# A change to a kernel

A Trainium2 kernel in Tile for eight cores. Each change is traced through the code before it is run; then its result is given, and at the end why.

## The inputs

From the reference program:

~~~python
D_MODEL = 1024
BATCH = 1
SEQ = 1024
DEPTH = 1
CHUNK = 64
Q_BLOCK = 128
N_HEADS_ATTN = 8
HEAD_DIM = 64
V_HEAD_DIM = 2 * HEAD_DIM
QK_WIDTH = N_HEADS_ATTN * 2 * HEAD_DIM
ATTN_WIDTH = N_HEADS_ATTN * V_HEAD_DIM
POOL_WINDOWS = (2, 4, 8, 16)
N_POOL_GROUPS = len(POOL_WINDOWS)
POOL_WIDTH = D_MODEL
POOL_GROUP_WIDTH = POOL_WIDTH // N_POOL_GROUPS
N_BRANCHES = 2
IN_WIDTH = 2 * QK_WIDTH + ATTN_WIDTH + POOL_WIDTH + N_BRANCHES * D_MODEL
D_FF = 4 * D_MODEL
NUM_BUCKETS = 32
MAX_DISTANCE = 128
NORM_EPS = 1e-6
SUBLN_EPS = 1e-5
NEG_INF = -1e30
kernel_name = "chunk_causal_diffattn_pool_gated_hybrid"
_drawn_inputs = setup_float32
def setup_float32(seed: int = 0) -> dict:
    key = jax.random.key(0)
    ks = jax.random.split(key, 20)
    f32 = jnp.float32
    nrm = lambda k, shape, s: jax.random.normal(k, shape, f32) * s
    return {
        "x": nrm(ks[0], (BATCH, SEQ, D_MODEL), 1.0),
        "ln_mix_g": 1.0 + nrm(ks[1], (DEPTH, D_MODEL), 0.02),
        "w_in": nrm(ks[2], (DEPTH, D_MODEL, IN_WIDTH), D_MODEL ** -0.5),
        "rel_bias_table": nrm(ks[3], (NUM_BUCKETS, N_HEADS_ATTN), 0.5),
        "lambda_q1": nrm(ks[4], (DEPTH, HEAD_DIM), 0.1),
        "lambda_k1": nrm(ks[5], (DEPTH, HEAD_DIM), 0.1),
        "lambda_q2": nrm(ks[6], (DEPTH, HEAD_DIM), 0.1),
        "lambda_k2": nrm(ks[7], (DEPTH, HEAD_DIM), 0.1),
        "subln_g": 1.0 + nrm(ks[8], (DEPTH, V_HEAD_DIM), 0.02),
        "w_proj_attn": nrm(ks[9], (DEPTH, ATTN_WIDTH, D_MODEL), ATTN_WIDTH ** -0.5),
        "w_pool_grp": nrm(ks[10], (DEPTH, N_POOL_GROUPS, POOL_GROUP_WIDTH, POOL_GROUP_WIDTH), POOL_GROUP_WIDTH ** -0.5),
        "pool_scale": 1.0 + nrm(ks[11], (DEPTH, POOL_WIDTH), 0.02),
        "w_proj_pool": nrm(ks[12], (DEPTH, POOL_WIDTH, D_MODEL), POOL_WIDTH ** -0.5),
        "w_out": nrm(ks[13], (DEPTH, D_MODEL, D_MODEL), D_MODEL ** -0.5),
        "ln_mlp_g": 1.0 + nrm(ks[14], (DEPTH, D_MODEL), 0.02),
        "w_mlp_up": nrm(ks[15], (DEPTH, D_MODEL, D_FF), D_MODEL ** -0.5),
        "w_mlp_down": nrm(ks[16], (DEPTH, D_FF, D_MODEL), D_FF ** -0.5),
        "ln_final_g": 1.0 + nrm(ks[17], (D_MODEL,), 0.02),
    }
def setup_float32(seed=0):
    import zlib
    import numpy as np
    out = dict(_drawn_inputs(seed))
    spreads = {}
    factors = {'ln_mix_g': 2.938,
     'lambda_k1': 4.504,
     'lambda_q2': 4.8,
     'subln_g': 53.491,
     'pool_scale': 17.472,
     'ln_mlp_g': 10.74,
     'ln_final_g': 8.198}
    for name, (base, spread) in spreads.items():
        noise = np.random.default_rng([zlib.crc32(name.encode()), seed]).standard_normal(out[name].shape)
        drawn = base * np.exp(spread * noise) if base else spread * noise
        out[name] = __import__('jax').numpy.asarray(drawn.astype(out[name].dtype))
    for name, factor in factors.items():
        out[name] = (out[name] * factor).astype(out[name].dtype)
    return out
def setup_inputs():
    return {k: jnp.asarray(v).astype(jnp.bfloat16) for k, v in setup_float32(0).items()}
~~~

## The kernel

This version passes the check below.

~~~python
import math
import numpy as np
import ml_dtypes
from concourse import mybir, bass
from concourse.libnrt import PhysicalAddress, get_dma_mask_from_physical, logical_to_physical_core_id
from concourse.kernels.custom_comms.operand import DstId, remote_transfer
BF = mybir.dt.bfloat16
F32 = mybir.dt.float32
ALU = mybir.AluOpType
ACTF = mybir.ActivationFunctionType
AX = mybir.AxisListType
GR = [list(range(8))]
P = 128
EPS = 1e-6
SUB_EPS = 1e-5
LAM_INIT = 0.8 - 0.6 * math.exp(-0.3 * 0)
def input_shard_spec():
    c = ("core_a", "core_b", "hbm")
    return {"rel_bias_table": (None, c)}
def _bucket(rel):
    nb, max_exact = 16, 8
    out = []
    for r in rel:
        n = abs(int(r))
        b = nb if r > 0 else 0
        if n < max_exact:
            out.append(b + n)
        else:
            v = np.log(np.float32(n) / np.float32(max_exact)) / np.float32(math.log(128 / max_exact)) * np.float32(nb - max_exact)
            out.append(b + min(max_exact + int(np.float32(v)), nb - 1))
    return out
def _onehot():
    rel = [n - 255 for n in range(384)]
    m = np.zeros((32, 384), np.float32)
    for n, b in enumerate(_bucket(rel)):
        m[b, n] += 1.0
        m[15, n] -= 1.0
    return m
def _band():
    t = np.zeros((8, 128, 4, 128), np.float32)
    tp, tt = np.meshgrid(np.arange(128), np.arange(128), indexing="ij")
    eye = np.eye(128, dtype=np.float32)
    for c in range(8):
        w = (2, 4, 8, 16)[c // 2]
        inside = (tt - tp >= 0) & (tt - tp < w)
        t[c, :, 0] = inside / w - eye
        t[c, :, 1] = (tt + 128 - tp < w) / w
        first = inside / np.minimum(tt + 1, w) - eye
        hi = first.astype(ml_dtypes.bfloat16).astype(np.float32)
        t[c, :, 2] = hi
        t[c, :, 3] = first - hi
    return t.reshape(8 * 128, 512).astype(ml_dtypes.bfloat16)
def _cores(arm):
    lg = arm.logical
    me = lg % 8
    node4 = arm.node_id_4 & 1
    phys = [logical_to_physical_core_id(lg - me + r, node4, trn_type="TRN2") for r in range(8)]
    return me, phys
def _a2a(tc, cc, sem, src, dst, ranks=range(8), wait=True):
    for arm in tc.SwitchCoreId([mybir.EngineType.Pool], n=256):
        me, phys = _cores(arm)
        masks = {r: get_dma_mask_from_physical(phys[me], phys[r]) for r in ranks}
        taken, tr = 0, []
        for r in sorted(ranks, key=lambda r: bin(masks[r]).count("1")):
            free = masks[r] & ~taken
            eng = [e for e in range(16) if free >> e & 1][:2]
            m = sum(1 << e for e in eng)
            taken |= m
            pa = PhysicalAddress.from_phys(phys[r])
            tr.append(remote_transfer(dst_ids=[DstId(rid=pa.rid, pnc=pa.pnc)], dma_engine_mask=m,
                                      remote_sem=cc.sems[sem].sem, src=src(r), dst=dst[:, me, :]))
        cc.remote_dma_fused(tr, local_sem=cc.sems[-1])
    if wait:
        cc.wait_inc(cc.sems[sem], 16, acquire=[dst[:]])
def _send0(tc, cc, src, dst):
    for arm in tc.SwitchCoreId([mybir.EngineType.Pool], n=256):
        me, phys = _cores(arm)
        m = get_dma_mask_from_physical(phys[me], phys[0])
        eng = [e for e in range(16) if m >> e & 1][:8]
        pa = PhysicalAddress.from_phys(phys[0])
        cc.remote_dma_fused([remote_transfer(dst_ids=[DstId(rid=pa.rid, pnc=pa.pnc)],
                                             dma_engine_mask=sum(1 << e for e in eng),
                                             remote_sem=cc.sems[me].sem, src=src, dst=dst(me))],
                            local_sem=cc.sems[-1])
def _recv0(tc, cc, waits):
    for arm in tc.SwitchCoreId([mybir.EngineType.Pool], n=256):
        me, _ = _cores(arm)
        if me == 0:
            for r, tiles in waits:
                cc.wait_inc(cc.sems[r], 40, acquire=tiles)
def kernel(tc, ins, outs):
    nc = tc.nc
    out = outs[0]
    V, S, G, T, SP = nc.vector, nc.scalar, nc.gpsimd, nc.tensor, nc.sync
    ident_d = nc.inline_tensor(np.eye(128).astype(ml_dtypes.bfloat16), name="c_ident")
    flip_d = nc.inline_tensor(np.ascontiguousarray(np.eye(128)[::-1]).astype(ml_dtypes.bfloat16), name="c_flip")
    oh_d = nc.inline_tensor(_onehot().astype(ml_dtypes.bfloat16), name="c_onehot")
    band_d = nc.inline_tensor(_band(), name="c_band")
    x_d = ins["x"][0]
    win_d = ins["w_in"][0].rearrange("(k p) (s c) -> p k s c", p=P, s=6)
    with tc.sbuf_pool(name="keep", bufs=1) as kp, \
         tc.sbuf_pool(name="wts", bufs=13) as wp, \
         tc.sbuf_pool(name="work", bufs=2) as wk, \
         tc.sbuf_pool(name="small", bufs=4) as sp4, \
         tc.psum_pool(name="ps", bufs=2) as pp, \
         nc.allow_non_contiguous_dma(reason="small strided loads"), \
         nc.allow_low_precision(reason="bf16 operands"), \
         tc.manual_schedule():
        early = tc.sbuf_pool(name="early", bufs=1, side="right")
        ep = early.__enter__()
        xt = [ep.tile([P, 1024], BF, name=f"x{i}") for i in range(8)]
        win = [ep.tile([P, 8, P], BF, name=f"win{s}") for s in range(4)]
        wg = ep.tile([P, 8, 256], BF, name="wg")
        ident = kp.tile([P, P], BF, name="ident")
        flip = kp.tile([P, P], BF, name="flip")
        tmp = [wk.tile([P, 8, P], BF, name="aT") for _ in range(2)]
        rows = tmp[0][0:24, 0, :]
        gfr = tmp[1][0:1, :, :].rearrange("o k p -> o (k p)")
        gall = kp.tile([P, 24], BF, name="gall")
        gallf = kp.tile([P, 24], F32, name="gallf")
        g1, psc, gm = gall[:, 0:8], gall[:, 8:16], gall[:, 16:24]
        g1f, gmf = gallf[:, 0:8], gallf[:, 16:24]
        onesr = tmp[0][0:1, 1, :]
        V.memset(onesr, 1.0)
        tab = kp.tile([32, 1], BF, name="tab")
        oh = ep.tile([32, 384], BF, name="oh")
        for i in range(4):
            SP.dma_start(out=xt[i][:], in_=x_d[i * P:(i + 1) * P, :])
        G.dma_start(out=ident[:], in_=ident_d[:, :])
        G.dma_start(out=tab[:], in_=ins["rel_bias_table"][:, :])
        G.dma_start(out=oh[:], in_=oh_d[:, :])
        G.dma_start(out=flip[:], in_=flip_d[:, :])
        for j, n in enumerate(("ln_mix_g", "pool_scale", "ln_mlp_g")):
            SP.dma_start(out=rows[8 * j:8 * j + 8, :], in_=ins[n][0].rearrange("(k p) -> k p", p=P))
        SP.dma_start(out=gfr, in_=ins["ln_final_g"][:].rearrange("(o c) -> o c", o=1))
        pid = SP.partition_id()
        for s in range(3):
            SP.dma_start(out=win[s][:], in_=win_d[:, :, s, bass.ds(pid * P, P)])
        lamv = ep.tile([P, 4, 64], BF, name="lamv")
        for i, n in enumerate(("lambda_q1", "lambda_k1", "lambda_q2", "lambda_k2")):
            SP.dma_start(out=xt[i + 4][:], in_=x_d[(i + 4) * P:(i + 5) * P, :])
            SP.dma_start(out=lamv[:, i, :], in_=ins[n][0].partition_broadcast(P))
        SP.dma_start(out=win[3][:], in_=win_d[:, :, 3, bass.ds(pid * P, P)])
        warm = wk.tile([P, 1024], BF, name="at")
        V.memset(warm[:], 0.0)
        one = kp.tile([P, 1], F32, name="one")
        V.memset(one[:], 1.0)
        S.activation(out=one[:], in_=one[:], func=ACTF.Exp)
        def heat(n, cols=512):
            wps = pp.tile([P, 512], F32, name="mm")
            for _ in range(n):
                T.matmul(out=wps[:, :cols], lhsT=warm[:, 0:P], rhs=warm[:, :cols], start=True, stop=True)
        heat(12)
        bsb = kp.tile([1, 384], BF, name="bsb")
        hank = kp.tile([P, 256], BF, name="hank")
        bv = bsb[0:1, :]
        hsrc = bass.AP(tensor=bv.tensor, offset=bv.offset, ap=[[bv.ap[0][0], 1], [1, P], [1, 256]])
        def ld_hank():
            bps = pp.tile([P, 384], F32, name="mm")
            T.matmul(out=bps[0:1, :], lhsT=tab[:], rhs=oh[:], start=True, stop=True)
            S.copy(out=bsb[:], in_=bps[0:1, :])
            SP.dma_start(out=hank[:], in_=hsrc)
        mhalf = kp.tile([P, 2], F32, name="mhalf")
        V.memset(mhalf[:], -0.5)
        qz = ep.tile([P, 2, 1024], BF, name="qz")
        V.memset(qz[64:128, 0, :], 0.0)
        V.memset(qz[0:64, 1, :], 0.0)
        hT = ep.tile([P, 8, 1024], BF, name="hT")
        kT = ep.tile([P, 1024], BF, name="kT")
        vt = ep.tile([P, 8, P], BF, name="vt")
        ut = ep.tile([P, 8, P], BF, name="ut")
        ssq = kp.tile([P, 8, 2], F32, name="ssq")
        ms = kp.tile([P, 8], F32, name="ms")
        rs = kp.tile([P, 8], F32, name="rs")
        sqa = wk.tile([P, 1024], BF, name="p0")
        sqv = wk.tile([P, 1024], BF, name="p1")
        def stats(i):
            S.activation(out=sqa[:, 0:512], in_=xt[i][:, 0:512], func=ACTF.Square, scale=1.0 / 32, accum_out=ssq[:, i, 0:1])
            V.scalar_tensor_tensor(out=sqv[:, 0:512], in0=xt[i][:, 512:1024], scalar=1.0 / 1024, in1=xt[i][:, 512:1024], op0=ALU.mult, op1=ALU.mult, accum_out=ssq[:, i, 1:2])
        def rstd(i):
            V.scalar_tensor_tensor(out=ms[:, i:i + 1], in0=ssq[:, i, 0:1], scalar=EPS, in1=ssq[:, i, 1:2], op0=ALU.add, op1=ALU.add)
            G.tensor_tensor(out=rs[:, i:i + 1], in0=ms[:, i:i + 1], in1=mhalf[:, 0:1], op=ALU.pow)
        def scale_x(i):
            V.tensor_scalar(out=xt[i][:], in0=xt[i][:], scalar1=rs[:, i:i + 1], scalar2=None, op0=ALU.mult)
        def trans(i, act):
            tp = pp.tile([P, 8, P], BF, name="S" if i == 3 else "tp")
            for k in range(8):
                T.transpose(out=tp[:, k, :], in_=xt[i][:, k * P:(k + 1) * P], identity=ident[:])
            if act:
                S.copy(out=hT[:, :, i * P:(i + 1) * P], in_=tp[:])
            else:
                V.tensor_copy(out=hT[:, :, i * P:(i + 1) * P], in_=tp[:])
        def fold(eng, w, c, k0=0, k1=8):
            eng.tensor_tensor(out=w[:, k0:k1, :], in0=w[:, k0:k1, :], in1=g1[:, k0:k1].unsqueeze(2).to_broadcast([P, k1 - k0, c]), op=ALU.mult)
        def pj(w, n):
            ps = pp.tile([P, 512], F32, name="mm")
            for k in range(8):
                T.matmul(out=ps[:], lhsT=w[:, k, :], rhs=hT[:, k, n * 512:(n + 1) * 512], start=(k == 0), stop=(k == 7))
            return ps
        def pj_q(n):
            sl = slice(n * 512, (n + 1) * 512)
            ps = pp.tile([P, 512], F32, name="mm")
            for t0 in (0, 256):
                for k in range(8):
                    T.matmul(out=ps[:, t0:t0 + 256], lhsT=win[0][:, k, :], rhs=hT[:, k, t0:t0 + 256], start=(k == 0), stop=(k == 7))
            S.mul(out=qz[0:64, 0, sl], in_=ps[0:64, :], mul=0.125)
            S.mul(out=qz[64:128, 1, sl], in_=ps[64:128, :], mul=0.125)
        def pj_k(n):
            ps = pj(win[1], n)
            S.copy(out=kT[:, n * 512:(n + 1) * 512], in_=ps[:])
        def pj_tok(w, dst, n):
            ps = pp.tile([P, 4, P], F32, name="S")
            for b in range(4):
                t0 = (n * 4 + b) * P
                for k in range(8):
                    T.matmul(out=ps[:, b, :], lhsT=hT[:, k, t0:t0 + P], rhs=w[:, k, :], start=(k == 0), stop=(k == 7))
            S.copy(out=dst[:, n * 4:(n + 1) * 4, :], in_=ps[:])
        stats(0)
        rstd(0)
        stats(1)
        rstd(1)
        scale_x(0)
        stats(2)
        rstd(2)
        scale_x(1)
        stats(3)
        tpg = pp.tile([P, 24], BF, name="tp")
        T.transpose(out=tpg[:], in_=rows, identity=ident[0:24, 0:24])
        S.copy(out=gall[:], in_=tpg[:])
        S.copy(out=gallf[:], in_=tpg[:])
        trans(0, True)
        heat(1)
        rstd(3)
        scale_x(2)
        trans(1, True)
        scale_x(3)
        fold(G, win[0], P, 0, 4)
        for k in range(4, 8):
            S.mul(out=win[0][:, k, :], in_=win[0][:, k, :], mul=g1f[:, k:k + 1])
        gf = kp.tile([P, 1024], BF, name="gf")
        gps = pp.tile([P, 1024], F32, name="S")
        for h in range(2):
            T.matmul(out=gps[:, h * 512:(h + 1) * 512], lhsT=onesr, rhs=gfr[:, h * 512:(h + 1) * 512], start=True, stop=True)
        trans(2, False)
        trans(3, False)
        ld_hank()
        S.copy(out=gf[:], in_=gps[:])
        gsub = kp.tile([P, 1], BF, name="gsub")
        SP.dma_start(out=gsub[:], in_=ins["subln_g"][0].rearrange("(p o) -> p o", o=1))
        SP.dma_start(out=wg[:], in_=ins["w_in"][0].rearrange("(k p) c -> p k c", p=P)[:, :, bass.ds(pid * 256 + 4096, 256)])
        band = ep.tile([P, 4, P], BF, name="band")
        SP.dma_start(out=band[:], in_=band_d[bass.ds(pid * P, P), :].rearrange("p (a t) -> p a t", a=4))
        wgrp = kp.tile([P, 4, 2, 256], BF, name="wgrp")
        SP.dma_start(out=wgrp[:], in_=ins["w_pool_grp"][0].rearrange("g (h p) d -> p g h d", p=P))
        xo = kp.tile([P, 1024], BF, name="xo")
        SP.dma_start(out=xo[:], in_=x_d[bass.ds(7 * P - pid * P, P), :])
        def ld_cols(ap, j):
            return ap.rearrange("(k p) c -> p k c", p=P)[:, :, j * 512:(j + 1) * 512], [8, 512]
        def ld_rows(ap, j):
            return ap.rearrange("(k p) c -> p k c", p=P)[:, j * 4:(j + 1) * 4, :], [4, 1024]
        views = ([ld_cols(ins["w_proj_pool"][0], j) for j in range(2)] + [ld_cols(ins["w_proj_attn"][0], j) for j in range(2)]
                 + [ld_cols(ins["w_out"][0], j) for j in range(2)] + [ld_cols(ins["w_mlp_up"][0], j) for j in range(8)]
                 + [ld_rows(ins["w_mlp_down"][0], j) for j in range(8)])
        big = []
        issued = [0]
        def load(upto):
            first = issued[0]
            for j in range(first, int(2 * upto)):
                view, shape = views[j // 2]
                if j % 2 == 0:
                    big.append(wp.tile([P] + shape, BF, name="big"))
                t, k0, k1 = big[j // 2], (j % 2) * shape[0] // 2, (j % 2 + 1) * shape[0] // 2
                if first and j == first:
                    G.memset(t[:, k0, 0:2], 0.0)
                SP.dma_start(out=t[:, k0:k1, :], in_=view[:, k0:k1, :])
            issued[0] = int(2 * upto)
        load(6.5)
        fold(G, win[1], P, 0, 4)
        fold(V, win[1], P, 4, 8)
        fold(G, win[2], P)
        for i in (4, 5):
            stats(i)
            rstd(i)
        pj_q(0)
        scale_x(4)
        stats(6)
        scale_x(5)
        rstd(6)
        stats(7)
        rstd(7)
        lt = ep.tile([P, 64], F32, name="lt")
        ls = kp.tile([P, 2], F32, name="ls")
        for j in range(2):
            V.scalar_tensor_tensor(out=lt[:], in0=lamv[:, 2 * j, :], scalar=1.0, in1=lamv[:, 2 * j + 1, :], op0=ALU.mult, op1=ALU.mult, accum_out=ls[:, j:j + 1])
        V.memset(hank[64:128, 192:256], -1e30)
        pj_k(0)
        scale_x(6)
        scale_x(7)
        le = kp.tile([P, 2], F32, name="le")
        S.activation(out=le[:], in_=ls[:], func=ACTF.Exp)
        pj_tok(win[2], vt, 0)
        fold(G, win[3], P, 0, 4)
        trans(4, True)
        trans(5, False)
        fold(V, win[3], P, 4, 8)
        fold(G, wg, 256)
        nlam = kp.tile([P, 1], F32, name="nlam")
        V.scalar_tensor_tensor(out=nlam[:], in0=le[:, 1:2], scalar=-LAM_INIT, in1=le[:, 0:1], op0=ALU.add, op1=ALU.subtract)
        gsubf = kp.tile([P, 1], F32, name="gsubf")
        V.tensor_scalar(out=gsubf[:], in0=gsub[:], scalar1=1.0 - LAM_INIT, scalar2=None, op0=ALU.mult)
        srcz = kp.tile([P, 8, P], BF, name="srcz")
        dstz = kp.tile([P, 8, P], BF, name="dstz")
        srcg = [kp.tile([P, 8, P], BF, name=f"srcg{j}") for j in range(2)]
        dstg = [kp.tile([P, 8, P], BF, name=f"dstg{j}") for j in range(2)]
        oT = [kp.tile([P, P], BF, name=f"oT{r}") for r in range(8)]
        def half_T(w, n, evac):
            box = []
            def u0():
                box.append(pp.tile([P, 512], F32, name="mm"))
                for k in range(4):
                    T.matmul(out=box[0][:], lhsT=w[:, k, :], rhs=hT[:, k, n * 512:(n + 1) * 512], start=(k == 0), stop=False)
            def u1():
                for k in range(4, 8):
                    T.matmul(out=box[0][:], lhsT=w[:, k, :], rhs=hT[:, k, n * 512:(n + 1) * 512], start=False, stop=(k == 7))
                return lambda: evac(box[0], n)
            return [(True, u0), (False, u1)]
        def half_tok(w, dst, n):
            box = []
            def part(b0):
                for b in (b0, b0 + 1):
                    t0 = (n * 4 + b) * P
                    for k in range(8):
                        T.matmul(out=box[0][:, b, :], lhsT=hT[:, k, t0:t0 + P], rhs=w[:, k, :], start=(k == 0), stop=(k == 7))
            def u0():
                box.append(pp.tile([P, 4, P], F32, name="mm"))
                part(0)
            def u1():
                part(2)
                return lambda: S.copy(out=dst[:, n * 4:(n + 1) * 4, :], in_=box[0][:])
            return [(True, u0), (False, u1)]
        def ev_q(ps, n):
            sl = slice(n * 512, (n + 1) * 512)
            S.mul(out=qz[0:64, 0, sl], in_=ps[0:64, :], mul=0.125)
            S.mul(out=qz[64:128, 1, sl], in_=ps[64:128, :], mul=0.125)
        def ev_k(ps, n):
            S.copy(out=kT[:, n * 512:(n + 1) * 512], in_=ps[:])
        def ev_g(j):
            def ev(ps, n):
                S.activation(out=srcg[j][:, n * 4:(n + 1) * 4, :], in_=ps[:].rearrange("p (b t) -> p b t", t=P), func=ACTF.Tanh, scale=0.5)
            return ev
        def pj_z(n):
            def u():
                ps = pp.tile([P, 4, P], F32, name="mm")
                for b in range(4):
                    t = n * 4 + b
                    mats = [(t, 2), (t, 3)] if t == 0 else [(t, 0), (t - 1, 1)]
                    for e, (tb, m) in enumerate(mats):
                        T.matmul(out=ps[:, b, :], lhsT=ut[:, tb, :], rhs=band[:, m, :], start=(e == 0), stop=(e == 1))
                return lambda: S.copy(out=srcz[:, n * 4:(n + 1) * 4, :], in_=ps[:])
            return [(True, u)]
        zz = kp.tile([P, 8, P], BF, name="zz")
        def grp(h):
            def u():
                ps = pp.tile([P, 4, P], F32, name="mm")
                for q in range(4):
                    g, d = 2 * h + q // 2, q % 2
                    for e in range(2):
                        T.matmul(out=ps[:, q, :], lhsT=wgrp[:, g, e, d * P:(d + 1) * P], rhs=dstz[:, 2 * g + e, :], start=(e == 0), stop=(e == 1))
                return lambda: V.tensor_tensor(out=zz[:, 4 * h:4 * h + 4, :], in0=ps[:], in1=psc[:, 4 * h:4 * h + 4].unsqueeze(2).to_broadcast([P, 4, P]), op=ALU.mult)
            return [(True, u)]
        def gated(dst, h, ps, r0):
            for j in range(2):
                V.scalar_tensor_tensor(out=dst.rearrange("p (a j) t -> p a j t", j=2)[:, :, j, :], in0=dstg[j][:, r0 + 2 * h:r0 + 2 + 2 * h, :], scalar=1.0,
                                       in1=ps[:].rearrange("p (a j) t -> p a j t", j=2)[:, :, j, :], op0=ALU.add, op1=ALU.mult)
        pmx = {}
        def quarters_P(h):
            def u(b):
                if b == 0:
                    pmx[h] = pp.tile([P, 4, P], F32, name="S" if h else "mm")
                proj_half(big[h], zz, pmx[h], b, b + 1)
            return [lambda b=b: u(b) for b in range(4)]
        def proj_half(w, rhs, ps, b0=0, b1=4):
            for b in range(b0, b1):
                for k in range(8):
                    T.matmul(out=ps[:, b, :], lhsT=w[:, k, b * P:(b + 1) * P], rhs=rhs[:, k, :], start=(k == 0), stop=(k == 7))
        oR = kp.tile([P, 8, P], BF, name="oR")
        coll = tc.collective(replica_groups=GR, shared_outs=[dstz[:], dstg[0][:], dstg[1][:], oR[:]], sems=5)
        cc = coll.__enter__()
        st = {}
        def qk(i, c):
            L = (i + 1) * P
            if i not in st:
                st[i] = dict(nm=sp4.tile([P, 2], F32, name="nm"), l=sp4.tile([P, 2], F32, name="lsum"), p=[None, None], s=[None, None])
            sp = st[i]["s"][c] = pp.tile([P, 1024], F32, name="S")
            b0 = max(0, (i - 1) * P)
            for n0 in range(0, L, 512):
                n1 = min(n0 + 512, L)
                lo, hi = max(n0, b0), n1
                has_b = hi > lo
                T.matmul(out=sp[:, n0:n1], lhsT=qz[:, c, i * P:(i + 1) * P], rhs=kT[:, n0:n1], start=True, stop=not has_b)
                if has_b:
                    h0 = lo - (i - 1) * P
                    T.matmul(out=sp[:, lo:hi], lhsT=flip[:], rhs=hank[:, h0:h0 + hi - lo], start=False, stop=True)
        def mx(i, c):
            s = st[i]
            V.tensor_reduce(out=s["nm"][:, c:c + 1], in_=s["s"][c][:, :(i + 1) * P], op=ALU.max, axis=AX.X, negate=True)
        def ex(i, c):
            s, L = st[i], (i + 1) * P
            s["p"][c] = pt = wk.tile([P, 1024], BF, name=f"p{c}")
            S.activation(out=pt[:, :L], in_=s["s"][c][:, :L], func=ACTF.Exp, bias=s["nm"][:, c:c + 1], accum_out=s["l"][:, c:c + 1])
        def combine(i):
            s, L = st[i], (i + 1) * P
            r1 = sp4.tile([P, 1], F32, name="r1")
            V.reciprocal(out=r1[:], in_=s["l"][:, 1:2])
            sc = sp4.tile([P, 1], F32, name="sc")
            V.scalar_tensor_tensor(out=sc[:], in0=r1[:], scalar=nlam[:], in1=s["l"][:, 0:1], op0=ALU.mult, op1=ALU.mult)
            s["a"] = at = wk.tile([P, 1024], BF, name="at")
            V.scalar_tensor_tensor(out=at[:, :L], in0=s["p"][1][:, :L], scalar=sc[:], in1=s["p"][0][:, :L], op0=ALU.mult, op1=ALU.add)
        def turn(i):
            s = st[i]
            tp = pp.tile([P, 8, P], BF, name="tp")
            for j in range(i + 1):
                T.transpose(out=tp[:, j, :], in_=s["a"][:, j * P:(j + 1) * P], identity=ident[:])
            s["tp"] = tp
        def ev_aT(i):
            s = st[i]
            s["aT"] = aT = wk.tile([P, 8, P], BF, name="aT")
            S.copy(out=aT[:, :i + 1, :], in_=s["tp"][:, :i + 1, :])
        def pv(i):
            s = st[i]
            op = pp.tile([P, P], F32, name="tp")
            for j in range(i + 1):
                T.matmul(out=op[:], lhsT=s["aT"][:, j, :], rhs=vt[:, j, :], start=(j == 0), stop=(j == i))
            s["op"] = op
        def osq(i):
            s = st[i]
            s["oss"] = oss = sp4.tile([P, 1], F32, name="oss")
            oj = wk.tile([P, P], BF, name="oj")
            S.activation(out=oj[:], in_=s["op"][:], func=ACTF.Square, accum_out=oss[:])
        def onrm(*blocks):
            w = len(blocks)
            om = sp4.tile([P, w], F32, name="om")
            for a, i in enumerate(blocks):
                s = st[i]
                e2 = sp4.tile([P, 1], F32, name="e2")
                V.tensor_scalar(out=e2[:], in0=s["l"][:, 0:1], scalar1=s["l"][:, 0:1], scalar2=SUB_EPS, op0=ALU.mult, op1=ALU.mult)
                V.scalar_tensor_tensor(out=om[:, a:a + 1], in0=s["oss"][:], scalar=1.0 / P, in1=e2[:], op0=ALU.mult, op1=ALU.add)
            orr = sp4.tile([P, w], F32, name="orr")
            G.tensor_tensor(out=orr[:], in0=om[:], in1=mhalf[:, 0:w], op=ALU.pow)
            for a, i in enumerate(blocks):
                st[i]["orr"] = orr[:, a:a + 1]
        def onorm(i):
            s = st[i]
            s["on"] = on = sp4.tile([P, P], BF, name="on")
            V.tensor_scalar(out=on[:], in0=s["op"][:], scalar1=s["orr"], scalar2=None, op0=ALU.mult)
        def oturn(i, tag="tp"):
            s = st[i]
            tp2 = pp.tile([P, P], BF, name=tag)
            T.transpose(out=tp2[:], in_=s["on"][:], identity=ident[:])
            s["tp2"] = tp2
        def ev_oT(i):
            S.mul(out=oT[i][:], in_=st[i]["tp2"][:], mul=gsubf[:])
        units = (half_T(win[0], 1, ev_q) + half_T(win[1], 1, ev_k) + pj_z(0) + half_tok(win[3], ut, 1) + half_tok(win[2], vt, 1)
                 + pj_z(1) + half_T(wg[:, :, 0:P], 0, ev_g(0)) + half_T(wg[:, :, 0:P], 1, ev_g(0))
                 + half_T(wg[:, :, P:2 * P], 0, ev_g(1)) + grp(1) + half_T(wg[:, :, P:2 * P], 1, ev_g(1)))
        units.insert(15, grp(0)[0])
        units2 = quarters_P(0) + quarters_P(1)
        def fill2(n):
            for _ in range(n):
                units2.pop(0)()
        pend = []
        def flush(n=0):
            while len(pend) > n:
                pend.pop(0)()
        def fill(n):
            for _ in range(n):
                opens, u = units.pop(0)
                if opens:
                    flush(1)
                e = u()
                if e:
                    pend.append(e)
        order = (1, 2, 3, 7, 6, 5, 4, 0)
        qk(1, 0)
        qk(1, 1)
        mx(1, 0)
        mx(1, 1)
        ex(1, 0)
        ex(1, 1)
        trans(6, True)
        trans(7, False)
        uu = half_tok(win[3], ut, 0)
        uu[0][1]()
        qk(2, 0)
        mx(2, 0)
        pend.append(uu[1][1]())
        ex(2, 0)
        zsrc = lambda r: srcz[:, 7 - r, :]
        for pos, i in enumerate(order[:6]):
            n, n2 = order[pos + 1], order[pos + 2]
            prev = order[pos - 1] if pos > 0 else None
            prev2 = order[pos - 2] if pos > 1 else None
            qk(n, 1)
            if prev2 is not None:
                ev_oT(prev2)
            if i != 5:
                flush()
            if prev is not None:
                pv(prev)
                osq(prev)
            if i == 5:
                fill(1)
            qk(n2, 0)
            combine(i)
            if i == 5:
                _a2a(tc, cc, 1, lambda r: srcg[0][:, 7 - r, :], dstg[0])
                load(9.5)
            if i == 5:
                flush(1)
            if prev is not None:
                onrm(prev)
            mx(n, 1)
            if i == 5:
                flush()
                _a2a(tc, cc, 2, lambda r: srcg[1][:, 7 - r, :], dstg[1], range(4, 8), False)
                load(10)
            if i == 7:
                fill(1)
            turn(i)
            ev_aT(i)
            if i == 6:
                fill(1)
                flush()
            ex(n, 1)
            if prev is not None:
                onorm(prev)
            if i == 7:
                _a2a(tc, cc, 0, zsrc, dstz)
                load(8.5)
            mx(n2, 0)
            ex(n2, 0)
            fill({1: 4, 2: 3, 3: 3, 7: 2, 6: 2, 5: 2}[i])
            if prev is not None:
                oturn(prev)
            flush(0 if i == 5 else 1)
        qk(0, 1)
        ev_oT(6)
        pv(5)
        osq(5)
        _a2a(tc, cc, 3, lambda r: oT[7 - r][:], oR, (6, 5, 4, 1, 0), False)
        combine(4)
        fill(1)
        assert not units
        mx(0, 1)
        onrm(5)
        turn(4)
        ex(0, 1)
        flush()
        ev_aT(4)
        _a2a(tc, cc, 2, lambda r: srcg[1][:, 7 - r, :], dstg[1], range(4))
        load(10.5)
        combine(0)
        onorm(5)
        fill2(2)
        turn(0)
        ev_aT(0)
        pv(4)
        oturn(5, "S")
        pv(0)
        osq(4)
        osq(0)
        ev_oT(5)
        _a2a(tc, cc, 3, lambda r: oT[7 - r][:], oR, (2,), False)
        onrm(4, 0)
        fill2(4)
        onorm(4)
        onorm(0)
        oturn(4, "S")
        ev_oT(4)
        fill2(1)
        oturn(0, "S")
        ev_oT(0)
        fill2(1)
        early.__exit__(None, None, None)
        lpool = tc.sbuf_pool(name="late", bufs=1, side="right", reuse_waits="tile")
        lp = lpool.__enter__()
        m1 = lp.tile([P, 8, P], F32, name="m1")
        _a2a(tc, cc, 3, lambda r: oT[7 - r][:], oR, (3, 7))
        load(22)
        cc.wait_inc(cc.sems[-1], 64, acquire_for_writing=[srcz[:], srcg[0][:], srcg[1][:]] + [t[:] for t in oT], block_collective=True)
        coll.__exit__(None, None, None)
        gated(m1[:, 0:4, :], 0, pmx[0], 4)
        gated(m1[:, 4:8, :], 1, pmx[1], 4)
        m2 = lp.tile([P, 8, P], F32, name="m2")
        mT = lp.tile([P, 8, P], BF, name="mT")
        for h in range(2):
            hs = slice(4 * h, 4 * h + 4)
            ps = pp.tile([P, 4, P], F32, name="mm")
            proj_half(big[2 + h], oR, ps)
            gated(m2[:, hs, :], h, ps, 0)
            V.tensor_tensor(out=mT[:, hs, :], in0=m2[:, hs, :], in1=m1[:, hs, :], op=ALU.add)
        x2 = lp.tile([P, 1024], F32, name="x2")
        x2b = lp.tile([P, 1024], BF, name="x2b")
        ss2 = kp.tile([P, 2], F32, name="ss2")
        h2T = lp.tile([P, 8, P], BF, name="h2T")
        sj = lp.tile([P, 1024], BF, name="sj")
        xp = [pp.tile([P, 256], F32, name="S"), pp.tile([P, 256], F32, name="S"), pp.tile([P, 512], F32, name="mm")]
        xc = [(0, 256), (256, 512), (512, 1024)]
        def wout(q, k0, k1):
            c0, c1 = xc[q]
            for k in range(k0, k1):
                T.matmul(out=xp[q][:], lhsT=mT[:, k, :], rhs=big[4 + c0 // 512][:, k, c0 % 512:c0 % 512 + c1 - c0], start=(k == 0), stop=(k == 7))
        def resid(dst, q, c0, c1):
            o = xc[q][0]
            V.scalar_tensor_tensor(out=dst[:, c0:c1], in0=xp[q][:, c0 - o:c1 - o], scalar=0.5, in1=xo[:, c0:c1], op0=ALU.mult, op1=ALU.add)
        tx = {}
        def x2turn(k0):
            tx[k0] = tp = pp.tile([P, 2, P], BF, name="tp")
            for k in range(2):
                T.transpose(out=tp[:, k, :], in_=x2b[:, (k0 + k) * P:(k0 + k + 1) * P], identity=ident[:])
        def ev_h2(k0, act):
            if act:
                for k in range(2):
                    S.mul(out=h2T[:, k0 + k, :], in_=tx[k0][:, k, :], mul=gmf[:, k0 + k:k0 + k + 1])
            else:
                V.tensor_tensor(out=h2T[:, k0:k0 + 2, :], in0=tx[k0][:], in1=gm[:, k0:k0 + 2].unsqueeze(2).to_broadcast([P, 2, P]), op=ALU.mult)
        for q in range(3):
            wout(q, 0, 4)
        wout(0, 4, 8)
        resid(x2b, 0, 0, 256)
        wout(1, 4, 8)
        resid(x2b, 1, 256, 512)
        wout(2, 4, 5)
        x2turn(0)
        ev_h2(0, True)
        wout(2, 5, 7)
        x2turn(2)
        ev_h2(2, True)
        wout(2, 7, 8)
        resid(x2b, 2, 512, 768)
        resid(x2b, 2, 768, 1024)
        actT = lp.tile([P, 32, P], BF, name="actT")
        def up(f, ps, k0, k1):
            for k in range(k0, k1):
                for b in range(4):
                    T.matmul(out=ps[:, b, :], lhsT=big[6 + f][:, k, b * P:(b + 1) * P], rhs=h2T[:, k, :], start=(k == 0 and b == 0), stop=(k == 7), skip_group_check=True)
        def act(f, ps):
            rl = wk.tile([P, 4, P], F32, name="p0")
            S.activation(out=rl[:], in_=ps[:], func=ACTF.Relu)
            V.tensor_tensor(out=actT[:, f * 4:f * 4 + 4, :], in0=rl[:], in1=rl[:], op=ALU.mult)
        up0 = pp.tile([P, 4, P], F32, name="mm")
        up(0, up0, 0, 2)
        up(0, up0, 2, 3)
        x2turn(4)
        ev_h2(4, False)
        up(0, up0, 3, 4)
        x2turn(6)
        ev_h2(6, True)
        resid(x2, 2, 512, 1024)
        resid(x2, 0, 0, 256)
        resid(x2, 1, 256, 512)
        up(0, up0, 4, 8)
        act(0, up0)
        for f in range(1, 8):
            ps = pp.tile([P, 4, P], F32, name="mm")
            up(f, ps, 0, 8)
            act(f, ps)
            if f == 1:
                for h in range(2):
                    hs = slice(h * 512, (h + 1) * 512)
                    S.activation(out=sj[:, hs], in_=x2[:, hs], func=ACTF.Square, accum_out=ss2[:, h:h + 1])
                sm = kp.tile([P, 1], F32, name="sm")
                V.tensor_tensor(out=sm[:], in0=ss2[:, 0:1], in1=ss2[:, 1:2], op=ALU.add)
                sm2 = kp.tile([P, 1], F32, name="sm2")
                V.tensor_scalar(out=sm2[:], in0=sm[:], scalar1=1.0 / 1024, scalar2=EPS, op0=ALU.mult, op1=ALU.add)
                r2 = kp.tile([P, 1], F32, name="r2")
                V.reciprocal(out=r2[:], in_=sm2[:])
        fin = [lp.tile([P, 1024], BF, name=f"fin{r}") for r in range(8)]
        rr = [lp.tile([P, 1], F32, name=f"rr{r}") for r in range(8)]
        for t in fin + rr:
            G.memset(t[:], 0.0)
        warm1 = kp.tile([P, 1], F32, name="warm1")
        S.activation(out=warm1[:], in_=one[:], func=ACTF.Sqrt)
        yd = [pp.tile([P, 512], F32, name="S") for _ in range(2)]
        yl = [pp.tile([P, P], F32, name="mm") for _ in range(2)]
        pieces = [(yd[0][:], 0, 512), (yd[1][:, 0:256], 512, 768), (yl[0][:], 768, 896), (yl[1][:], 896, 1024)]
        def down(fb, p):
            acc, c0, c1 = pieces[p]
            T.matmul(out=acc, lhsT=actT[:, fb, :], rhs=big[14 + fb // 4][:, fb % 4, c0:c1], start=(fb == 0), stop=(fb == 31))
        for ps, fbs in (((0, 1), range(4)), ((2, 3), range(4)), ((0, 1, 2, 3), range(4, 22))):
            for fb in fbs:
                for p in ps:
                    down(fb, p)
        for p in range(4):
            for fb in range(22, 32):
                down(fb, p)
        x3 = lp.tile([P, 1024], F32, name="x3")
        x3g = lp.tile([P, 1024], BF, name="x3g")
        own = lp.tile([P, 1024], BF, name="own")
        ss3 = kp.tile([P, 5], F32, name="ss3")
        G.memset(ss3[:, 4:5], EPS)
        sm4 = kp.tile([P, 1], F32, name="sm4")
        r3 = kp.tile([P, 1], F32, name="r3")
        with tc.collective(replica_groups=GR, shared_outs=[t[:] for t in fin + rr], sems=9) as cc:
            def x3_piece(p):
                acc, c0, c1 = pieces[p]
                V.scalar_tensor_tensor(out=x3[:, c0:c1], in0=acc, scalar=r2[:], in1=x2[:, c0:c1], op0=ALU.mult, op1=ALU.add)
                S.activation(out=sj[:, c0:c1], in_=x3[:, c0:c1], func=ACTF.Square, scale=1.0 / 32, accum_out=ss3[:, p:p + 1])
            def send_piece(p):
                _, c0, c1 = pieces[p]
                V.tensor_tensor(out=x3g[:, c0:c1], in0=x3[:, c0:c1], in1=gf[:, c0:c1], op=ALU.mult)
                _send0(tc, cc, x3g[:, c0:c1], lambda me: fin[me][:, c0:c1])
            for p in range(2):
                x3_piece(p)
                send_piece(p)
            x3_piece(2)
            x3_piece(3)
            send_piece(2)
            send_piece(3)
            V.tensor_reduce(out=sm4[:], in_=ss3[:], op=ALU.add, axis=AX.X)
            V.reciprocal(out=sm4[:], in_=sm4[:])
            S.activation(out=r3[:], in_=sm4[:], func=ACTF.Sqrt)
            _send0(tc, cc, r3[:], lambda me: rr[me][:])
            for c0 in (0, 512):
                V.tensor_scalar(out=own[:, c0:c0 + 512], in0=x3g[:, c0:c0 + 512], scalar1=r3[:], scalar2=None, op0=ALU.mult)
            _recv0(tc, cc, [(r, [fin[r][:], rr[r][:]]) for r in range(8)])
            cc.wait_inc(cc.sems[-1], 40, acquire_for_writing=[x3g[:, 0:512], x3g[:, 512:768], x3g[:, 768:896], x3g[:, 896:1024], r3[:]], block_collective=True)
        for r in (1, 4, 5, 6, 2, 3, 7):
            for c0, c1 in ((0, 512), (512, 1024)) if r == 1 else ((0, 1024),):
                V.tensor_scalar(out=fin[r][:, c0:c1], in0=fin[r][:, c0:c1], scalar1=rr[r][:], scalar2=None, op0=ALU.mult)
        for arm in tc.SwitchCoreId([mybir.EngineType.SP], n=256):
            if _cores(arm)[0] == 0:
                for r in (0, 1, 4, 5, 6, 2, 3, 7):
                    t = fin[r] if r else own
                    for c0, c1 in ((0, 512), (512, 1024)) if r < 2 else ((0, 1024),):
                        SP.dma_start(out=out[0][(7 - r) * P:(8 - r) * P, c0:c1], in_=t[:, c0:c1])
        lpool.__exit__(None, None, None)
~~~

## The check

Each version is built for the chip and then run in the instruction-level simulator with its race detector on. The run must end, and the outputs must be finite and agree with the reference within bounds. A version can fail by a data race, a semaphore race, a deadlock, NaN or inf, wrong values, a read of memory that it has not written, or a refusal by the build. The simulator fills memory that was never written with NaN and refuses most reads of bytes that still belong to an earlier tile. Tile gives a tile its slot at its first write; tiles of one tag take their slots in the order in which the code first writes them, while other ready work may be reordered; a deadlock over slots is found when the kernel is built. The race detector takes semaphore waits and drains, with what follows from them, as order. Queue order serves between TensorE's matmuls and transposes, except in the row-tile case below; on another engine it does not order a compute instruction's write after an earlier compute instruction's read, whatever the distance. It also counts as data races, when nothing orders them, two engines on one PSUM bank and 32-partition quadrant, reads included; two matmuls from different row tiles of one tiling mode into one bank and quadrant; and two Pool instructions in which different Q7 cores both read or both write the same 16 partitions, the cores being counted from each operand's start partition. A wait on an engine's compute instruction covers its earlier compute instructions. Most reads of SBUF or PSUM bytes last written under another tensor's name are refused, padding included.

## Change 1, to the kernel above

~~~diff
--- before.py
+++ after.py
@@ -72,6 +72,18 @@
         cc.remote_dma_fused(tr, local_sem=cc.sems[-1])
     if wait:
         cc.wait_inc(cc.sems[sem], 16, acquire=[dst[:]])
+def _share4(tc, cc, src, dst):
+    for arm in tc.SwitchCoreId([mybir.EngineType.Pool], n=256):
+        me, phys = _cores(arm)
+        tr = []
+        for j in range(4):
+            r = me // 4 * 4 + j
+            m = 15 << 4 * ((me + j) % 4)
+            assert m & ~get_dma_mask_from_physical(phys[me], phys[r]) == 0
+            pa = PhysicalAddress.from_phys(phys[r])
+            tr.append(remote_transfer(dst_ids=[DstId(rid=pa.rid, pnc=pa.pnc)], dma_engine_mask=m,
+                                      remote_sem=cc.sems[4].sem, src=src, dst=dst[:, 3 - me % 4, :, :]))
+        cc.remote_dma_fused(tr, local_sem=cc.sems[-1])
 def _send0(tc, cc, src, dst):
     for arm in tc.SwitchCoreId([mybir.EngineType.Pool], n=256):
         me, phys = _cores(arm)
@@ -108,7 +120,7 @@
          tc.manual_schedule():
         early = tc.sbuf_pool(name="early", bufs=1, side="right")
         ep = early.__enter__()
-        xt = [ep.tile([P, 1024], BF, name=f"x{i}") for i in range(8)]
+        xt = [ep.tile([P, 1024], BF, name=f"x{i}") for i in range(5)]
         win = [ep.tile([P, 8, P], BF, name=f"win{s}") for s in range(4)]
         wg = ep.tile([P, 8, 256], BF, name="wg")
         ident = kp.tile([P, P], BF, name="ident")
@@ -134,11 +146,12 @@
             SP.dma_start(out=rows[8 * j:8 * j + 8, :], in_=ins[n][0].rearrange("(k p) -> k p", p=P))
         SP.dma_start(out=gfr, in_=ins["ln_final_g"][:].rearrange("(o c) -> o c", o=1))
         pid = SP.partition_id()
-        for s in range(3):
+        for s in range(2):
             SP.dma_start(out=win[s][:], in_=win_d[:, :, s, bass.ds(pid * P, P)])
+        SP.dma_start(out=xt[4][:], in_=x_d[bass.ds(7 * P - (pid % 4) * P, P), :])
+        SP.dma_start(out=win[2][:], in_=win_d[:, :, 2, bass.ds(pid * P, P)])
         lamv = ep.tile([P, 4, 64], BF, name="lamv")
         for i, n in enumerate(("lambda_q1", "lambda_k1", "lambda_q2", "lambda_k2")):
-            SP.dma_start(out=xt[i + 4][:], in_=x_d[(i + 4) * P:(i + 5) * P, :])
             SP.dma_start(out=lamv[:, i, :], in_=ins[n][0].partition_broadcast(P))
         SP.dma_start(out=win[3][:], in_=win_d[:, :, 3, bass.ds(pid * P, P)])
         warm = wk.tile([P, 1024], BF, name="at")
@@ -165,8 +178,13 @@
         qz = ep.tile([P, 2, 1024], BF, name="qz")
         V.memset(qz[64:128, 0, :], 0.0)
         V.memset(qz[0:64, 1, :], 0.0)
-        hT = ep.tile([P, 8, 1024], BF, name="hT")
+        hT = ep.tile([P, 8, 512], BF, name="hT")
+        hX = ep.tile([P, 8, P], BF, name="hX")
+        hR = ep.tile([P, 4, 8, P], BF, name="hR")
         kT = ep.tile([P, 1024], BF, name="kT")
+        dstz = kp.tile([P, 8, P], BF, name="dstz")
+        dstg = [kp.tile([P, 8, P], BF, name=f"dstg{j}") for j in range(2)]
+        oR = kp.tile([P, 8, P], BF, name="oR")
         vt = ep.tile([P, 8, P], BF, name="vt")
         ut = ep.tile([P, 8, P], BF, name="ut")
         ssq = kp.tile([P, 8, 2], F32, name="ssq")
@@ -186,16 +204,23 @@
             tp = pp.tile([P, 8, P], BF, name="S" if i == 3 else "tp")
             for k in range(8):
                 T.transpose(out=tp[:, k, :], in_=xt[i][:, k * P:(k + 1) * P], identity=ident[:])
-            if act:
+            if i == 4:
+                V.tensor_copy(out=hX[:, 0:5, :], in_=tp[:, 0:5, :])
+                S.copy(out=hX[:, 5:8, :], in_=tp[:, 5:8, :])
+            elif act:
                 S.copy(out=hT[:, :, i * P:(i + 1) * P], in_=tp[:])
             else:
                 V.tensor_copy(out=hT[:, :, i * P:(i + 1) * P], in_=tp[:])
         def fold(eng, w, c, k0=0, k1=8):
             eng.tensor_tensor(out=w[:, k0:k1, :], in0=w[:, k0:k1, :], in1=g1[:, k0:k1].unsqueeze(2).to_broadcast([P, k1 - k0, c]), op=ALU.mult)
+        def hs(k, n):
+            return hR[:, :, k, :] if n else hT[:, k, :]
+        def ht(k, t):
+            return hR[:, t - 4, k, :] if t > 3 else hT[:, k, t * P:(t + 1) * P]
         def pj(w, n):
             ps = pp.tile([P, 512], F32, name="mm")
             for k in range(8):
-                T.matmul(out=ps[:], lhsT=w[:, k, :], rhs=hT[:, k, n * 512:(n + 1) * 512], start=(k == 0), stop=(k == 7))
+                T.matmul(out=ps[:], lhsT=w[:, k, :], rhs=hs(k, n), start=(k == 0), stop=(k == 7))
             return ps
         def pj_q(n):
             sl = slice(n * 512, (n + 1) * 512)
@@ -205,15 +230,11 @@
                     T.matmul(out=ps[:, t0:t0 + 256], lhsT=win[0][:, k, :], rhs=hT[:, k, t0:t0 + 256], start=(k == 0), stop=(k == 7))
             S.mul(out=qz[0:64, 0, sl], in_=ps[0:64, :], mul=0.125)
             S.mul(out=qz[64:128, 1, sl], in_=ps[64:128, :], mul=0.125)
-        def pj_k(n):
-            ps = pj(win[1], n)
-            S.copy(out=kT[:, n * 512:(n + 1) * 512], in_=ps[:])
         def pj_tok(w, dst, n):
             ps = pp.tile([P, 4, P], F32, name="S")
             for b in range(4):
-                t0 = (n * 4 + b) * P
                 for k in range(8):
-                    T.matmul(out=ps[:, b, :], lhsT=hT[:, k, t0:t0 + P], rhs=w[:, k, :], start=(k == 0), stop=(k == 7))
+                    T.matmul(out=ps[:, b, :], lhsT=ht(k, n * 4 + b), rhs=w[:, k, :], start=(k == 0), stop=(k == 7))
             S.copy(out=dst[:, n * 4:(n + 1) * 4, :], in_=ps[:])
         stats(0)
         rstd(0)
@@ -277,60 +298,59 @@
         load(6.5)
         fold(G, win[1], P, 0, 4)
         fold(V, win[1], P, 4, 8)
-        fold(G, win[2], P)
-        for i in (4, 5):
-            stats(i)
-            rstd(i)
+        stats(4)
+        rstd(4)
+        fold(G, win[2], P, 0, 4)
         pj_q(0)
         scale_x(4)
-        stats(6)
-        scale_x(5)
-        rstd(6)
-        stats(7)
-        rstd(7)
+        fold(V, win[2], P, 4, 8)
         lt = ep.tile([P, 64], F32, name="lt")
         ls = kp.tile([P, 2], F32, name="ls")
         for j in range(2):
             V.scalar_tensor_tensor(out=lt[:], in0=lamv[:, 2 * j, :], scalar=1.0, in1=lamv[:, 2 * j + 1, :], op0=ALU.mult, op1=ALU.mult, accum_out=ls[:, j:j + 1])
         V.memset(hank[64:128, 192:256], -1e30)
-        pj_k(0)
-        scale_x(6)
-        scale_x(7)
         le = kp.tile([P, 2], F32, name="le")
+        coll = tc.collective(replica_groups=GR, shared_outs=[hR[:], dstz[:], dstg[0][:], dstg[1][:], oR[:]], sems=6)
+        cc = coll.__enter__()
+        kps = pp.tile([P, 512], F32, name="mm")
+        for k in range(8):
+            if k == 4:
+                trans(4, True)
+            T.matmul(out=kps[:], lhsT=win[1][:, k, :], rhs=hs(k, 0), start=(k == 0), stop=(k == 7))
+        _share4(tc, cc, hX[:], hR)
+        S.copy(out=kT[:, 0:512], in_=kps[:])
         S.activation(out=le[:], in_=ls[:], func=ACTF.Exp)
+        fold(G, win[3], P, 0, 4)
         pj_tok(win[2], vt, 0)
-        fold(G, win[3], P, 0, 4)
-        trans(4, True)
-        trans(5, False)
         fold(V, win[3], P, 4, 8)
-        fold(G, wg, 256)
+        fold(G, wg, 256, 0, 2)
+        cc.wait_inc(cc.sems[4], 16, acquire=[hR[:]])
+        fold(G, wg, 256, 2, 8)
         nlam = kp.tile([P, 1], F32, name="nlam")
         V.scalar_tensor_tensor(out=nlam[:], in0=le[:, 1:2], scalar=-LAM_INIT, in1=le[:, 0:1], op0=ALU.add, op1=ALU.subtract)
         gsubf = kp.tile([P, 1], F32, name="gsubf")
         V.tensor_scalar(out=gsubf[:], in0=gsub[:], scalar1=1.0 - LAM_INIT, scalar2=None, op0=ALU.mult)
         srcz = kp.tile([P, 8, P], BF, name="srcz")
-        dstz = kp.tile([P, 8, P], BF, name="dstz")
         srcg = [kp.tile([P, 8, P], BF, name=f"srcg{j}") for j in range(2)]
-        dstg = [kp.tile([P, 8, P], BF, name=f"dstg{j}") for j in range(2)]
         oT = [kp.tile([P, P], BF, name=f"oT{r}") for r in range(8)]
         def half_T(w, n, evac):
             box = []
             def u0():
                 box.append(pp.tile([P, 512], F32, name="mm"))
+                box.append(box[0][:].rearrange("p (b t) -> p b t", t=P) if n else box[0][:])
                 for k in range(4):
-                    T.matmul(out=box[0][:], lhsT=w[:, k, :], rhs=hT[:, k, n * 512:(n + 1) * 512], start=(k == 0), stop=False)
+                    T.matmul(out=box[1], lhsT=w[:, k, :], rhs=hs(k, n), start=(k == 0), stop=False)
             def u1():
                 for k in range(4, 8):
-                    T.matmul(out=box[0][:], lhsT=w[:, k, :], rhs=hT[:, k, n * 512:(n + 1) * 512], start=False, stop=(k == 7))
+                    T.matmul(out=box[1], lhsT=w[:, k, :], rhs=hs(k, n), start=False, stop=(k == 7))
                 return lambda: evac(box[0], n)
             return [(True, u0), (False, u1)]
         def half_tok(w, dst, n):
             box = []
             def part(b0):
                 for b in (b0, b0 + 1):
-                    t0 = (n * 4 + b) * P
                     for k in range(8):
-                        T.matmul(out=box[0][:, b, :], lhsT=hT[:, k, t0:t0 + P], rhs=w[:, k, :], start=(k == 0), stop=(k == 7))
+                        T.matmul(out=box[0][:, b, :], lhsT=ht(k, n * 4 + b), rhs=w[:, k, :], start=(k == 0), stop=(k == 7))
             def u0():
                 box.append(pp.tile([P, 4, P], F32, name="mm"))
                 part(0)
@@ -383,9 +403,6 @@
             for b in range(b0, b1):
                 for k in range(8):
                     T.matmul(out=ps[:, b, :], lhsT=w[:, k, b * P:(b + 1) * P], rhs=rhs[:, k, :], start=(k == 0), stop=(k == 7))
-        oR = kp.tile([P, 8, P], BF, name="oR")
-        coll = tc.collective(replica_groups=GR, shared_outs=[dstz[:], dstg[0][:], dstg[1][:], oR[:]], sems=5)
-        cc = coll.__enter__()
         st = {}
         def qk(i, c):
             L = (i + 1) * P
@@ -487,8 +504,6 @@
         mx(1, 1)
         ex(1, 0)
         ex(1, 1)
-        trans(6, True)
-        trans(7, False)
         uu = half_tok(win[3], ut, 0)
         uu[0][1]()
         qk(2, 0)
@@ -587,7 +602,7 @@
         m1 = lp.tile([P, 8, P], F32, name="m1")
         _a2a(tc, cc, 3, lambda r: oT[7 - r][:], oR, (3, 7))
         load(22)
-        cc.wait_inc(cc.sems[-1], 64, acquire_for_writing=[srcz[:], srcg[0][:], srcg[1][:]] + [t[:] for t in oT], block_collective=True)
+        cc.wait_inc(cc.sems[-1], 80, acquire_for_writing=[hX[:], srcz[:], srcg[0][:], srcg[1][:]] + [t[:] for t in oT], block_collective=True)
         coll.__exit__(None, None, None)
         gated(m1[:, 0:4, :], 0, pmx[0], 4)
         gated(m1[:, 4:8, :], 1, pmx[1], 4)
~~~

### Trace

1. The hunks in order.
- `_share4`: new; four transfers per core into `hR`, remote semaphore `sems[4]`, local `sems[-1]`.
- `xt`: 8 tiles become 5.
- Loads: `xt[4]` receives x block 7 - pid%4; the loads of blocks 4..7 go.
- `hT` is halved; `hX` [P,8,128] and `hR` [P,4,8,128] are new in `early`; `dstz`, `dstg`, `oR` are declared earlier.
- `trans`: for i = 4, VectorE and ScalarE split the evacuation of one PSUM tile.
- `hs`, `ht`: choose `hT` or `hR`; `pj_k` is removed.
- Middle: one `stats`/`rstd`/`scale_x`; the collective is entered earlier with `sems=6`; `kps` is built around `trans(4, True)`; `wait_inc(sems[4], 16)`; folds are split.
- `half_T`, `half_tok`: read through `hs`/`ht`; `box[1]` is a view.
- `trans(6)`, `trans(7)` removed; the final local wait goes from 64 to 80 and adds `hX`.

2. Which rows travel? Core 0 loads `7 * P - 0`, block 7, and writes slot `3 - me % 4` = 3. Core 2 loads block 5 into slot 1; core 3 loads block 4 into slot 0; core 7 loads block 4 into slot 0 of cores 4..7. `ht(k, t)` reads slot t - 4, so t = 7 reads slot 3, block 7. The mapping agrees. The row slice spans 512..1023, within x. `r = me // 4 * 4 + j` gives each core exactly four senders with four distinct slots, so all of `hR` is written and no two writers overlap.

3. Do the semaphore counts agree? Each transfer uses `15 << 4 * ((me + j) % 4)`, four engines. For me = 1 the nibbles are 1, 2, 3, 0: disjoint. The passing `_a2a` sends on two engines to eight cores and waits for 16, and `_send0` makes five sends on eight engines and waits for 40, so a transfer adds one per engine. Four senders times four is 16, matching the wait on `sems[4]`. Locally, the old calls make 8+4+8+5+4+1+2 = 32 transfers, 64 increments; four more of four engines give 80. With `sems=6`, `sems[-1]` is index 5, and `_a2a` uses only 0..3, so `sems[4]` has a single use. No other increment can meet its wait.

4. Does `assert m & ~get_dma_mask_from_physical(...) == 0` hold? The mask function is not printed. The peers are cores 0..3 or 4..7 only, and no printed line says that their masks lack an engine. This stays a residual risk.

5. Can a peer write `hR` too soon? `hR` is in `shared_outs`, like `dstz`, and no local instruction writes it or read its bytes under another tile of the pool. `coll.__enter__()` precedes `_share4`. The reads of `hR` are matmuls traced after `wait_inc(..., acquire=[hR[:]])`; the earlier ones, `pj_tok(win[2], vt, 0)` and the `kps` loop, use n = 0 and therefore `hT`. The first `hR` reader is in `units`, at `half_T(win[0], 1, ev_q)`. The reads are closed by the acquire.

6. Is the split evacuation a bank conflict? `tp` is 8*128*2 = 2048 bytes, one bank. VectorE reads bytes 0..1279 and ScalarE 1280..2047 on all partitions, so overlapping reads would be a race. Both reads go through the same tile, and Tile's bank tracking serialises accesses of two engines to a bank within one tensor, whatever the columns. Thus ScalarE waits for VectorE. Each writes its own part of `hX`, and `_share4` reads all of it after both. The suspicion closes.

7. Does `trans(4)` spoil the open group in `kps`? The transposes go to a "tp" slot, `kps` to an "mm" slot. The Trainium skill's PSUM page limits the clearing of written bits to the bank that is written, so k = 4..7 still add to k = 0..3. PSUM tags stay at two "mm", four "S" and two "tp" banks.

8. Could the engines wait in a ring? TensorE needs `scale_x(4)` on VectorE, which needs `rstd(4)`'s pow on Pool. Pool has the `win[1]` fold ahead of it. VectorE reaches the `tp` copy after the `lt` products and the `hank` memset; `hank` comes from `ld_hank`, issued earlier. Pool reaches `_share4` without waiting for another core's `hR`, and each core sends before it waits, so no cycle crosses cores. `S.copy(out=kT...)` frees `kps` before the later "mm" tiles need it.

9. Are the new operands legal? `hs(k, 1)` is [P,4,128], outer step 1024 elements, inner contiguous; partitions stay in dim 0. `box[1]` views one 2 KiB bank as [P,4,128], matching it. `evac(box[0], n)` still gets the tile, so `ps[0:64, :]` holds. `ht` yields [P,128]. Source `hX[:]` and `hR[:, 3 - me % 4, :, :]` are both [P,8,128].

10. Is the name `hs` clobbered? Later `hs = slice(4 * h, ...)` rebinds it in the same function, and `half_T`'s closures look it up late. All units are consumed by `assert not units`, before the rebinding. `quarters_P` does not call `hs`. Closed.

11. Do removed blocks leave unwritten data? `xt[5..7]` have no reader: `stats`, `scale_x` and `trans` run only for 0..4. `ssq`, `ms` and `rs` are touched in columns 0..4. `fold` covers `win[2]` as 0..4 and 4..8, and `wg` as 0..2 and 2..8, each half once. `le` is still written before `nlam`. Early space shrinks: -6 KiB of `xt`, -8 of `hT`, +2 of `hX`, +8 of `hR`.

12. `hX` and `hR` are in `early`, which exits before `wait_inc(cc.sems[-1], 80, acquire_for_writing=[hX[:], ...])`. Could a late tile overwrite `hX` while a transfer reads it? `m1 = lp.tile(...)` precedes that wait, but a slot is taken at first write, and the first late write is `gated(m1...)`, after the wait. There is also order between cores: each group peer sends its `_a2a` data only after its own `sems[4]` reached 16, which includes this core's read of `hX` for that peer. Those `_a2a` arrivals feed `gated`, `proj_half(big[2 + h], oR, ps)` and the rest. The bytes are safe. Whether the builder accepts naming a tile of an exited pool is not shown by a printed line.

13. `pid % 4` inside `bass.ds` is a new register expression; bass lowers expressions to register operations, and no printed line excludes the modulo.

14. Weighing: data placement, counts, bank order and the first reads of `hR` all close. The riskiest new access is the remote read of `hX` past the exit of `early`, closed for bytes by `acquire_for_writing=[hX[:], ...]` with count 80 ahead of the first late write. What remains is unseen builder behaviour, namely the mask assertion and the late use of `hX`; a failure there would most likely be a refusal. The forecast is a pass.

Verdict before the run: it passes the check (chance of passing: 69 in 100).

### Result

The version passed the check.

## Why change 1 passed

A near version failed with a semaphore race:

~~~text
concourse.bass_interp.WorkerRaceCondition: Worker process crashed during simulation: 1 (exit code 1), 5 (exit code 1), 6 (exit code 1), 8 (exit code 1)
Worker 1 raised bass_rust.SemaphoreRace: PE (I-6176) waits for semaphore $106 collective_5_88 >= 16, which can be met by core 0 (I-368) (incremented it to 4), Pool (I-368) (incremented it to 20) and also by Pool (I-368) (incremented it to 20): on hardware the wait may pass after either.
(The other workers' errors are in this exception's `raised`, and on stderr.)
~~~

From that version to this one:

~~~diff
--- before.py
+++ after.py
@@ -83,5 +83,5 @@
             pa = PhysicalAddress.from_phys(phys[r])
             tr.append(remote_transfer(dst_ids=[DstId(rid=pa.rid, pnc=pa.pnc)], dma_engine_mask=m,
-                                      remote_sem=cc.sems[5].sem, src=src, dst=dst[:, 3 - me % 4, :, :]))
+                                      remote_sem=cc.sems[4].sem, src=src, dst=dst[:, 3 - me % 4, :, :]))
         cc.remote_dma_fused(tr, local_sem=cc.sems[-1])
 def _send0(tc, cc, src, dst):
@@ -325,5 +325,5 @@
         fold(V, win[3], P, 4, 8)
         fold(G, wg, 256, 0, 2)
-        cc.wait_inc(cc.sems[5], 16, acquire=[hR[:]])
+        cc.wait_inc(cc.sems[4], 16, acquire=[hR[:]])
         fold(G, wg, 256, 2, 8)
         nlam = kp.tile([P, 1], F32, name="nlam")
~~~

The change could most easily have broken at its choice of semaphore. `_share4` counts two different things: the four pushes into this core's `hR`, its own push to itself among them, and this core's own sends reading `hX`. Here they land on separate semaphores: `remote_sem=cc.sems[4].sem` and `local_sem=cc.sems[-1]`, which with `sems=6` is index 5. Four senders times four engines give the 16 of `cc.wait_inc(cc.sems[4], 16, acquire=[hR[:]])`, and nothing else uses that semaphore.

The near version put the remote increments and the wait on `cc.sems[5]`, the same semaphore as the local one. The message shows it: PE waits for `collective_5_88 >= 16`, core 0 raises it to 4, and Pool (I-368) raises it to 20. The number I-368 stands both for core 0's increment of 4, one transfer on four engines, and for the local step of 16, the four transfers of one call, so it is the `_share4` send. PE is named as the waiter because `cc.wait_inc` executes nothing by itself here: the later accesses to `hR`, which are matmuls, wait for the count. The local 16 could meet the wait with peers' rows still missing from `hR`.

The rule is the checker's: an increment that a wait for at least a count did not count, but that can help to meet it in place of those it counted, must be ordered after the wait or after the increments that the wait counted. Here the Pool's 16 alone can meet the wait, and core 0's 4 is ordered after neither. The Trainium skill's DMA page gives the kindred hazard of two DMAs in flight sharing one semaphore, whose wait can pass before the earlier DMA's data has landed. No run on a chip is shown. The local total of 80 also closes: 32 old transfers at two engines, plus 16.

The trace in hindsight. The forecast was right. Step 3 decided it: it placed `sems[-1]` at index 5, found `sems[4]` used once, and recounted 16 and 80. The result settles, for this build and simulator, the mask assertion of step 4, the `pid % 4` expression of step 13 and the late naming of `hX` in step 12. Steps 4, 12 and 13 rested on lines or builder behaviour left out.

To carry over. When a new transfer with a remote count of its own joins a collective whose local completions use `sems[-1]`, raise `sems` if no index is free, and work out which index `-1` then names, so that local completions cannot meet the wait for a remote count in place of the arrivals that it counts.
